# A change to a kernel

A Trainium2 kernel in Tile. Each change is traced through the code before it is run; then its result is given, and at the end why.

## The inputs

From the reference program:

~~~python
D_MODEL = 2048
BATCH = 1
SEQ = 256
DEPTH = 1
GLA_VALUE_WIDTH = D_MODEL // 2
GLA_HEADS = 4
GLA_DV = GLA_VALUE_WIDTH // GLA_HEADS
GLA_DK = GLA_DV // 2
GLA_KEY_WIDTH = GLA_HEADS * GLA_DK
GLA_GATE_RANK = 16
GLA_GATE_NORMALIZER = 16.0
HGRN_WIDTH = D_MODEL // 2
HGRN_EXPAND = 128
HGRN_HEADS = HGRN_WIDTH // HGRN_EXPAND
HGRN_DV = HGRN_WIDTH // HGRN_HEADS
CHUNK = 64
D_FF = 5504
EPS = 1e-6
SPLIT_SIZES = (
    GLA_KEY_WIDTH,
    GLA_KEY_WIDTH,
    GLA_VALUE_WIDTH,
    GLA_VALUE_WIDTH,
    GLA_GATE_RANK,
    HGRN_WIDTH,
    HGRN_WIDTH,
    HGRN_WIDTH,
    HGRN_WIDTH,
    D_MODEL,
    D_MODEL,
)
IN_WIDTH = 2 * GLA_KEY_WIDTH + 2 * GLA_VALUE_WIDTH + GLA_GATE_RANK + 4 * HGRN_WIDTH + 2 * D_MODEL
kernel_name = "hybrid_gla_hgrn2_macaron_sandwich"
_drawn_inputs = setup_inputs
def setup_inputs(seed: int = 0) -> dict:
    key = jax.random.key(seed)
    ks = jax.random.split(key, 24)
    def dense(k, shape, fan_in):
        return jax.random.normal(k, shape, jnp.float32) * (fan_in ** -0.5)
    def gain(k, shape):
        return 1.0 + 0.05 * jax.random.normal(k, shape, jnp.float32)
    return {
        "x": jax.random.normal(ks[0], (BATCH, SEQ, D_MODEL), jnp.float32),
        "ffn1_pre_norm": gain(ks[1], (DEPTH, D_MODEL)),
        "ffn1_w_gate": dense(ks[2], (DEPTH, D_MODEL, D_FF), D_MODEL),
        "ffn1_w_up": dense(ks[3], (DEPTH, D_MODEL, D_FF), D_MODEL),
        "ffn1_w_down": dense(ks[4], (DEPTH, D_FF, D_MODEL), D_FF),
        "ffn1_post_norm": gain(ks[5], (DEPTH, D_MODEL)),
        "mix_pre_norm": gain(ks[6], (DEPTH, D_MODEL)),
        "w_in": dense(ks[7], (DEPTH, D_MODEL, IN_WIDTH), D_MODEL),
        "gla_w_gk_up": dense(ks[8], (DEPTH, GLA_GATE_RANK, GLA_KEY_WIDTH), GLA_GATE_RANK),
        "gla_b_gk": 0.02 * jax.random.normal(ks[9], (DEPTH, GLA_KEY_WIDTH), jnp.float32),
        "gla_norm": gain(ks[10], (DEPTH, GLA_DV)),
        "hgrn_lb_logits": 0.1 * jax.random.normal(ks[11], (DEPTH + 1, HGRN_WIDTH), jnp.float32),
        "hgrn_norm": gain(ks[12], (DEPTH, HGRN_DV)),
        "w_branch_gla": dense(ks[13], (DEPTH, GLA_VALUE_WIDTH, D_MODEL), GLA_VALUE_WIDTH),
        "w_branch_hgrn": dense(ks[14], (DEPTH, HGRN_WIDTH, D_MODEL), HGRN_WIDTH),
        "b_branch_gates": 0.02 * jax.random.normal(ks[15], (DEPTH, 2, D_MODEL), jnp.float32),
        "w_out": dense(ks[16], (DEPTH, D_MODEL, D_MODEL), D_MODEL),
        "mix_post_norm": gain(ks[17], (DEPTH, D_MODEL)),
        "ffn2_pre_norm": gain(ks[18], (DEPTH, D_MODEL)),
        "ffn2_w_gate": dense(ks[19], (DEPTH, D_MODEL, D_FF), D_MODEL),
        "ffn2_w_up": dense(ks[20], (DEPTH, D_MODEL, D_FF), D_MODEL),
        "ffn2_w_down": dense(ks[21], (DEPTH, D_FF, D_MODEL), D_FF),
        "ffn2_post_norm": gain(ks[22], (DEPTH, D_MODEL)),
    }
def setup_inputs(seed=0):
    import zlib
    import numpy as np
    out = dict(_drawn_inputs(seed))
    spreads = {}
    factors = {'gla_b_gk': 8.0, 'hgrn_lb_logits': 8.0, 'b_branch_gates': 8.0, 'ffn2_post_norm': 3.583}
    for name, (base, spread) in spreads.items():
        noise = np.random.default_rng([zlib.crc32(name.encode()), seed]).standard_normal(out[name].shape)
        drawn = base * np.exp(spread * noise) if base else spread * noise
        out[name] = __import__('jax').numpy.asarray(drawn.astype(out[name].dtype))
    for name, factor in factors.items():
        out[name] = (out[name] * factor).astype(out[name].dtype)
    return out
~~~

## The kernel

This version passes the check below. Parts that the changes do not touch are left out, as marked.

~~~python
from contextlib import ExitStack
import concourse.bass as bass
import concourse.tile as tile
from concourse import mybir
from concourse._compat import with_exitstack
F32 = mybir.dt.float32
F32R = mybir.dt.float32r
BF16 = mybir.dt.bfloat16
U8 = mybir.dt.uint8
AF = mybir.ActivationFunctionType
ALU = mybir.AluOpType
AX = mybir.AxisListType
P = 128
D = 2048
NT = 2
KT = D // P
DFF = 5504
FKT = DFF // P
EPS = 1e-6
CB = 512
GATE_NORMALIZER = 16.0
LEVELS = (1, 2, 4, 8, 16, 32, 64)
TAIL = 4
LINE = 256
RW = -(-2 * (16 + CB) * 4 // LINE) * LINE // 4
STEPS = ((3, 2, 2, 2), (6, 2, 2, 2))
RING = 5
AHEAD = 3
SUMS = (1, 3, 4, 6)
O_GQ, O_GK, O_GV, O_GO, O_CODE = 0, 512, 1024, 2048, 3072
O_HQ, O_HF, O_HI, O_HO, O_ZG, O_ZH = 3088, 4112, 5136, 6160, 7184, 9232
class Side:
    def __init__(self):
        self.light, self.heavy, self.due = [], [], False
    def _step(self, queue, g):
        try:
            next(g)
        except StopIteration:
            queue.remove(g)
    def spawn(self, g):
        self.light.append(g)
        self._step(self.light, g)
    def pump(self):
        for g in list(self.light):
            self._step(self.light, g)
        self.due = len(self.heavy) < 2 or not self.due
        if self.due:
            for g in self.heavy[:2]:
                self._step(self.heavy, g)
    def flush(self):
        while self.light:
            for g in list(self.light):
                self._step(self.light, g)
    def until(self, ready):
        while not ready():
            self.pump()
@with_exitstack
def kernel_body(ctx: ExitStack, tc: tile.TileContext, a: dict, out: bass.AP):
    nc = tc.nc
    side = Side()
    const = ctx.enter_context(tc.tile_pool(name="const", bufs=1))
    hpool = ctx.enter_context(tc.tile_pool(name="hpool", bufs=1))
    tpool = ctx.enter_context(tc.tile_pool(name="tpool", bufs=1))
    ring = ctx.enter_context(tc.tile_pool(name="ring", bufs=RING))
    rows = ctx.enter_context(tc.tile_pool(name="rows", bufs=3))
    small = ctx.enter_context(tc.tile_pool(name="small", bufs=4))
    work = ctx.enter_context(tc.tile_pool(name="work", bufs=2))
    psum = ctx.enter_context(tc.tile_pool(name="psum", bufs=8, space=bass.MemoryType.PSUM))
    uid, last = [0], [None]
    def nm(s):
        uid[0] += 1
        return f"{s}_{uid[0]}"
    def ps_tile(s="ps"):
        return psum.tile([P, CB], F32, tag="ps", name=nm(s))
    h = [[hpool.tile([P, CB], F32, name=f"h{t}_{n}") for n in range(4)] for t in range(NT)]
    nhalf = const.tile([P, 4], F32, name="nhalf")
    nc.vector.memset(nhalf, -0.5)
    warm = const.tile([P, 1], F32, name="warm")
    wcol = const.tile([P, KT], F32, name="wcol")
    ident = const.tile([P, P], F32, name="ident")
    nc.scalar.dma_start(ident, a["c_ident"])
    small.tile([P, 32], F32, tag="fill", name="fill", bufs=1)
    def ring_alloc(w):
        hi, lo = [ring.tile([P, RW], F32R, tag=s, name=nm(s))[:, :2 * w]
                  .rearrange("p (i c) -> p i c", i=2) for s in ("whi", "wlo")]
        return [(hi, lo)]
    def wload(src: bass.AP, w: int, apart=False):
        raw = ring.tile([P, RW], F32, tag="raw", name=nm("raw"))[:, :2 * w].rearrange(
            "p (i c) -> p i c", i=2)
        for i in range(2) if apart else [slice(0, 2)]:
            nc.sync.dma_start(raw[:, i, :], src[:, i, :])
        return raw, apart
    def wchunk(src: bass.AP, w: int, alloc=ring_alloc, raw=None):
        raw, apart = raw or wload(src, w)
        parts = alloc(w)
        if len(parts) == 1:
            hi, lo = parts[0]
            for i in range(2) if apart else [slice(0, 2)]:
                split_into(hi[:, i, :], lo[:, i, :], raw[:, i, :])
            return [(hi[:, i, :], lo[:, i, :]) for i in range(2)]
        for i, (hi, lo) in enumerate(parts):
            split_into(hi, lo, raw[:, i, :])
        return parts
    def split_into(hi, lo, src):
        last[0] = nc.scalar.activation(hi, src, AF.Copy)
        nc.vector.tensor_tensor(lo, src, hi.bitcast(F32), op=ALU.subtract)
    def mm3(ps, x, w, start, stop):
        (xhi, xlo), (whi, wlo) = x, w
        nc.tensor.matmul(ps, lhsT=xhi, rhs=whi, start=start, stop=False)
        nc.tensor.matmul(ps, lhsT=xlo, rhs=whi, start=False, stop=False)
        nc.tensor.matmul(ps, lhsT=xhi, rhs=wlo, start=False, stop=stop)
    def gemm_block(w_dram, c0, w, lhs, nkt=KT, held=None, raws=(), ready=()):
        raws, ready = list(raws), list(ready)
        nb = -(-w // CB)
        pss = [[ps_tile(f"mm{t}") for _ in range(nb)] for t in range(NT)]
        def chunk(k0, alloc):
            if ready:
                return ready.pop(0)
            raw = raws.pop(0) if raws else None
            return wchunk(w_dram[k0 * P:(k0 + 2) * P, c0:c0 + w].rearrange("(k p) c -> p k c", p=P),
                          w, alloc, raw)
        def mm(t, k0, parts):
            for i, part in enumerate(parts):
                kt = k0 + i
                x = lhs(t, kt)
                for j, ps in enumerate(pss[t]):
                    sl = slice(j * (w // nb), (j + 1) * (w // nb))
                    mm3(ps[:, :w // nb], x, (part[0][:, sl], part[1][:, sl]),
                        kt == 0, kt == nkt - 1)
# ... lines 130 to 146 left out
    def operand_sums(x, new_part, out):
        yield
        n = len(SUMS)
        groups = [(slice(2 * u0, 2 * u1 + 1, 2 * (u1 - u0)), slice(g, g + 2))
                  for g, (u0, u1) in zip(range(0, n, 2), zip(SUMS[::2], SUMS[1::2]))]
        free = []
        def view():
            if not free:
                t = row_tile("sums")
                free.extend(t[:, i, :n * P].rearrange("p (k c) -> p k c", c=P) for i in range(3))
            return free.pop(0)
        ab = []
        for t in range(NT):
            for i in range(2):
                ab.append(view())
                for k, g in groups:
                    k = slice(k.start + i, k.stop + i, k.step)
                    nc.vector.tensor_tensor(ab[-1][:, g, :], x[0][t][:, k, :].bitcast(F32),
                                            x[1][t][:, k, :].bitcast(F32), op=ALU.add)
                yield
        a11, a12, a21, a22 = ab
        d, s2, s3, s4 = [view() for _ in range(4)]
        nc.vector.tensor_tensor(d, a22, a21, op=ALU.subtract)
        nc.vector.scalar_tensor_tensor(s2, d, -1.0, a11, op0=ALU.mult, op1=ALU.subtract)
        yield
        nc.vector.tensor_tensor(s3, a11, a21, op=ALU.subtract)
        nc.vector.tensor_tensor(s4, a12, s2, op=ALU.add)
        for name, s in (("d", d), ("s2", s2), ("s3", s3), ("s4", s4)):
            yield
            hi, lo = [new_part(i).rearrange("p i c -> p (i c)")[:, :n * P]
                      .rearrange("p (k c) -> p k c", c=P) for i in range(2)]
            split_into(hi, lo, s)
            out[name] = hi, lo
    def gemm_pair(ws, c0, w, lhs, sums, ready):
        c = [[ps_tile(f"c{t}{i}") for i in range(2)] for t in range(NT)]
        p = {}
        begun = set()
        nu = KT // 2
        def part(name, u):
            hi, lo = sums[name]
            i = SUMS.index(u)
            return hi[:, i, :], lo[:, i, :]
        def product(ps, x, wp, key, stop=False):
            mm3(ps[:, :w], x, wp, key not in begun, stop)
            begun.add(key)
        def block(i, kt):
            return ws[i][kt * P:(kt + 1) * P, c0:c0 + w]
        def load(i, k0, c0=c0, w=w):
            return wload(ws[i][k0 * P:(k0 + 2) * P, c0:c0 + w].rearrange("(k p) c -> p k c", p=P), w)
        def split(i, k0, c0=c0, w=w):
            return wchunk(None, w, raw=load(i, k0, c0, w))
        def add(o, x, y, op=ALU.add):
            nc.vector.tensor_tensor(o, x, y, op=op)
        for u in range(nu):
            k0 = 2 * u
            last_sum = u == SUMS[-1]
            if u not in SUMS:
                if u or not ready:
                    ready = [split(0, k0)] + ([split(1, k0)] if u == nu - 1 else [])
                if u == nu - 1:
                    p1, p5, p6, p7 = [p[s][:, :w] for s in ("p1", "p5", "p6", "p7")]
                    t0, t1 = row_tile("psum"), row_tile("psum")
                    r00, ru, r10 = [t0[:, i, :w] for i in range(3)]
                    r01, r11 = [t1[:, i, :w] for i in range(2)]
                    nc.scalar.copy(r00, p1)
                    add(ru, r00, p6)
                    add(r10, ru, p7)
                    add(t1[:, 0:2, :w], t0[:, 1:3, :w],
                        p5.unsqueeze(1).broadcast_to([P, 2, w]))
                for i in range(2):
                    parts = ready.pop(0) if ready else split(i, k0)
                    for t in range(NT):
                        for j in range(2):
                            product(c[t][i], lhs(t, k0 + j), parts[j], (t, i),
                                    u == nu - 1 and j == 1)
                    side.pump()
                continue
            ra, rb = [ring.tile([P, RW], F32, tag="raw", name=nm("raw"))[:, :2 * w]
                      .rearrange("p (i c) -> p i c", i=2) for _ in range(2)]
            wsum, hi, lo = [row_tile(n, d)[:, :, :w] for n, d in
                            (("wsum", F32), ("wsumh", F32R), ("wsuml", F32R))]
            nc.sync.dma_start(ra[:, 0, :], block(0, k0))
            nc.sync.dma_start(ra[:, 1, :], block(1, k0 + 1))
            for i in range(2):
                nc.sync.dma_start(wsum[:, i, :], block(1, k0))
                nc.gpsimd.dma_start(wsum[:, i, :], block(i, k0 + i), accum_op=ALU.add)
            nc.sync.dma_start(rb[:, 1, :], block(0, k0 + 1))
            first = wchunk(None, w, raw=(ra, False))
            add(rb[:, 0, :], wsum[:, 0, :], ra[:, 1, :])
            add(wsum[:, 2, :], rb[:, 0, :], rb[:, 1, :])
            second = wchunk(None, w, raw=(rb, False))
            split_into(hi, lo, wsum)
            third = [(hi[:, i, :], lo[:, i, :]) for i in range(3)]
            if not p:
                for name in ("p1", "p6", "p5", "p7"):
                    p[name] = ps_tile(name)
            product(p["p1"], lhs(0, k0), first[0], "p1", last_sum)
            product(c[0][1], part("s4", u), first[1], (0, 1))
            product(c[0][0], lhs(0, k0 + 1), second[1], (0, 0))
            side.pump()
            product(p["p6"], part("s2", u), second[0], "p6", last_sum)
            product(p["p5"], part("d", u), third[0], "p5", last_sum)
            product(p["p7"], part("s3", u), third[1], "p7", last_sum)
            product(c[1][0], lhs(1, k0 + 1), third[2], (1, 0))
            side.pump()
# ... lines 252 to 254 left out
        for (t, i), x, op in (((0, 0), r00, ALU.add), ((1, 0), r10, ALU.add),
                              ((0, 1), r01, ALU.subtract), ((1, 1), r11, ALU.subtract)):
            add(c[t][i][:, :w], c[t][i][:, :w], x, op)
        return *[[c[t][i] for t in range(NT)] for i in range(2)], ready
    def row_tile(s, dt=F32):
        return rows.tile([P, 3, CB], dt, tag="row", name=nm(s))
    def load_bcast(t, name, n, after):
        with tc.issue_after(after.ins):
            nc.scalar.dma_start(t, a[name][:, n * CB:(n + 1) * CB].broadcast_to([P, CB]))
    def rstd(ss, n, width, tag):
        v = small.tile([P, width], F32, tag=f"{tag}v", name=nm("v"))
        nc.gpsimd.tensor_scalar(v, ss, 1.0 / n, EPS, op0=ALU.mult, op1=ALU.add)
        r = small.tile([P, width], F32, tag=f"{tag}r", name=nm("r"))
        nc.gpsimd.tensor_tensor(r, v, nhalf[:, :width], op=ALU.pow)
        return r
    def transpose4(dst_ps, src, n=4):
        for i in range(n):
            nc.tensor.transpose(dst_ps[:, i * P:(i + 1) * P], src[:, i * P:(i + 1) * P], ident)
    def tiles4(x):
        return x.rearrange("p (k c) -> p k c", c=P)
    def new_xT():
        x = [None] * NT, [None] * NT, [0] * NT
        for t in range(NT):
            alloc_xT(x, t)
        return x
    def alloc_xT(x, t):
        for part, s in zip(x, ("xhi", "xlo")):
            part[t] = tpool.tile([P, KT, P], F32R, tag=f"{s}{t}", name=nm(f"{s}{t}"))
    def lhs_of(x):
        def lhs(t, kt):
            side.until(lambda: x[2][t] > kt)
            return x[0][t][:, kt, :], x[1][t][:, kt, :]
        return lhs
    def to_T(x, t, n, src):
        ps = ps_tile()
        transpose4(ps, src)
        sl = slice(4 * n, 4 * n + 4)
        split_into(x[0][t][:, sl, :], x[1][t][:, sl, :], tiles4(ps))
        x[2][t] = 4 * n + 4
    def rstd4(ss, scale, tag):
        c = 1.0 / (D * scale * scale)
        v = small.tile([P, 4], F32, tag=f"{tag}v", name=nm("v"))
        nc.gpsimd.tensor_tensor(v[:, 0:1], ss[:, 0:1], ss[:, 1:2], op=ALU.add)
        nc.gpsimd.tensor_tensor(v[:, 1:2], v[:, 0:1], ss[:, 2:3], op=ALU.add)
        nc.gpsimd.tensor_scalar(v[:, 2:3], v[:, 1:2], c, EPS / (scale * scale),
                                op0=ALU.mult, op1=ALU.add)
        nc.gpsimd.tensor_scalar(v[:, 3:4], ss[:, 3:4], c, v[:, 2:3], op0=ALU.mult, op1=ALU.add)
        r = small.tile([P, 1], F32, tag=f"{tag}r", name=nm("r"))
        nc.gpsimd.tensor_tensor(r, v[:, 3:4], nhalf[:, :1], op=ALU.pow)
        return r
    def square(src, ss, n):
        sq = work.tile([P, CB], BF16, tag="sq", name=nm("sq"), bufs=1)
        nc.scalar.activation(sq, src, AF.Square, accum_out=ss[:, n:n + 1])
    def first_norm(x, rs, wcol):
        ss = [small.tile([P, 4], F32, tag="ss2", name=nm("ss2")) for _ in range(NT)]
        def piece(t, n):
            ps = ps_tile()
            transpose4(ps, h[t][n])
            for k in range(4 * n, 4 * n + 4):
                hi, lo, src = x[0][t][:, k, :], x[1][t][:, k, :], ps[:, k % 4 * P:(k % 4 + 1) * P]
                w = wcol[:, k:k + 1]
                nc.scalar.activation(hi, src, AF.Copy, scale=w)
                nc.vector.scalar_tensor_tensor(lo, src, w, hi.bitcast(F32),
                                               op0=ALU.mult, op1=ALU.subtract)
            x[2][t] = 4 * n + 4
        def squares(*tns):
            for t, n in tns:
                square(h[t][n], ss[t], n)
# ... lines 323 to 339 left out
    def out_proj(w_dram, nkt, lhs, post, scale, pre, homes, following):
        acc = [[None] * 4 for _ in range(NT)]
        wpost, wpre, free = [], [], []
        nxt, rs, ready = ([None] * NT, [None] * NT, [0] * NT), [None, None], []
        def load(kt, hf, alloc=ring_alloc):
            return wchunk(w_dram[kt * P:(kt + 1) * P, hf * 1024:(hf + 1) * 1024]
                          .rearrange("p (n c) -> p n c", n=2), CB, alloc)
        def mm(t, n, kt, parts):
            if acc[t][n] is None:
                acc[t][n] = ps_tile(f"acc{t}{n}")
            mm3(acc[t][n], lhs(t, kt), parts[n % 2], kt == 0, kt == nkt - 1)
        order = [(kt, hf) for hf in range(2) for kt in range(2)]
        order += [(kt, hf) for kt in range(2, nkt - TAIL) for hf in range(2)]
        for i, (kt, hf) in enumerate(order):
# ... lines 354 to 358 left out
                        t3 = row_tile("row")
# ... lines 360 to 367 left out
        tail = [[(kt, load(kt, hf, homes[hf * TAIL + i]))
                 for i, kt in enumerate(range(nkt - TAIL, nkt))] for hf in range(2)]
        def finish(t, ss):
            r1 = rstd4(ss, scale, "n1")
            def settle(n):
                nc.vector.scalar_tensor_tensor(h[t][n], acc[t][n], r1, h[t][n],
                                               op0=ALU.mult, op1=ALU.add)
            if pre is None:
                for n in range(4):
                    settle(n)
                    eng = nc.sync if n % 2 else nc.scalar
                    eng.dma_start(out[t * P:(t + 1) * P, n * CB:(n + 1) * CB], h[t][n])
                return
            ss2 = small.tile([P, 4], F32, tag="ss2", name=nm("ss2"))
            alloc_xT(nxt, t)
            us = []
            def ahead(n):
                settle(n)
                u = work.tile([P, CB], F32, tag="tmp", name=nm("u"), bufs=3)
                nc.vector.tensor_tensor(u, h[t][n], wpre[n], op=ALU.mult)
                us.append(u)
            ahead(0)
            ahead(1)
            for n, steps in enumerate(STEPS[t]):
                for _ in range(steps):
                    yield
                to_T(nxt, t, n, us[n])
                if n < 2:
                    ahead(n + 2)
                else:
                    for m in (2 * n - 4, 2 * n - 3):
                        square(h[t][m], ss2, m)
            rs[t] = rstd4(ss2, 1.0, f"n2{t}")
        for t in range(NT):
            ss = small.tile([P, 4], F32, tag="ss", name=nm("ss"))
# ... lines 403 to 412 left out
            side.spawn(finish(t, ss))
        return nxt, rs, ready
    def ffn(pre, x, rs, post, pre_next, begin=None, ready=(), following=None):
        with ExitStack() as fctx:
            fwork = fctx.enter_context(tc.tile_pool(name=nm("fwork"), bufs=2, reuse_waits="tile"))
            fpool = fctx.enter_context(tc.tile_pool(name=nm("fpool"), bufs=1, reuse_waits="tile"))
            raws = begin() if begin else ()
            def held(w):
                hi, lo = [fpool.tile([P, 2, w], F32R, tag="hT", name=nm("held"), bufs=11)
                          for _ in range(2)]
                return [(hi, lo)]
            xl = lhs_of(x)
            hT, sums = [], {}
            def new_part(i):
                s = ("hkhi", "hklo")[i]
                return fwork.tile([P, 2, NT * P], F32R, tag=s, name=nm(s), bufs=4)
            def finish(t, f0, w, u, s):
                hn = fwork.tile([P, CB], F32, tag="hn", name=nm("hn"))
                nc.vector.scalar_tensor_tensor(hn[:, :w], u[:, :w], rs[t], s[:, :w],
                                               op0=ALU.mult, op1=ALU.mult)
                yield
                tp = ps_tile()
                transpose4(tp, hn, w // P)
                nc.scalar.activation(hT[f0 // CB][:, :w // P, t * P:(t + 1) * P],
                                     tiles4(tp[:, :w]), AF.Copy)
            for f0 in range(0, DFF, CB):
# ... lines 439 to 447 left out
                for t in range(NT):
                    st = fwork.tile([P, CB], F32, tag="silu", name=nm("silu"))
# ... lines 450 to 454 left out
                hT.append(fpool.tile([P, 4, NT * P], F32, tag="hT", name=nm("hT"), bufs=11))
                for t in range(NT):
                    side.spawn(finish(t, f0, w, u[t], s[t]))
            parts = {}
            def lhs(t, kt):
                g2 = kt // 2
                if g2 not in parts:
                    n = min(2, FKT - g2 * 2)
                    hi, lo = new_part(0), new_part(1)
                    c = g2 % 2 * 2
                    split_into(hi[:, :n, :], lo[:, :n, :], hT[g2 // 2][:, c:c + n, :])
                    parts[g2] = hi, lo
                hi, lo = parts[g2]
                return hi[:, kt % 2, t * P:(t + 1) * P], lo[:, kt % 2, t * P:(t + 1) * P]
            def in_x(i):
                def alloc(w):
                    s = ("xhi1", "xlo1")[i]
                    t = tpool.tile([P, KT, P], F32R, tag=s, name=nm("held"))
                    v = t.rearrange("p k c -> p (k c)").rearrange("p (s i c) -> p s i c", s=2, i=2)
                    return [(v[:, 0], v[:, 1])]
                return alloc
            homes = [in_x(0), in_x(1)] + [ring_alloc] * 2 + [held] * 4
            return out_proj(a[pre + "_w_down"], FKT, lhs, post, 0.5, pre_next, homes, following)
    def mixer(x, rs, ready, following):
        xl = lhs_of(x)
        w_in = a["w_in"]
        with ExitStack() as mctx:
            mp = mctx.enter_context(tc.tile_pool(name="mp", bufs=1, reuse_waits="tile"))
            mp.tile([P, 56], F32, name="mfill")
            b2 = mctx.enter_context(tc.tile_pool(name="b2", bufs=1, reuse_waits="tile"))
            oT, state = {}, {}
            def blk(s, dt=F32):
                return b2.tile([P, CB], dt, tag="b", name=nm(s), bufs=30)
            def held(w):
                return [(blk("held", F32R), blk("held", F32R)) for _ in range(2)]
            q = gemm_block(w_in, O_GQ, CB, xl, held=held, ready=ready)
            diag = mp.tile([P, P], U8, name="diag")
# ... lines 492 to 496 left out
            masks = mp.tile([P, masked, 4, 64], U8, name="masks")
# ... lines 498 to 506 left out
            lb = mp.tile([P, 8], F32, name="lb")
            lc = mp.tile([P, 8], F32, name="lc")
            lm = mp.tile([P, 8], F32, name="lm")
# ... lines 510 to 520 left out
            gnorm = mp.tile([P, 256], F32, name="gnorm")
            nc.scalar.dma_start(gnorm, a["gla_norm"].broadcast_to([P, 256]))
            hnorm = mp.tile([P, P], F32, name="hnorm")
            nc.scalar.dma_start(hnorm, a["hgrn_norm"].broadcast_to([P, P]))
            gk = mp.tile([17, CB], F32, name="gk")
# ... lines 526 to 528 left out
            for t in range(NT):
                r = mp.tile([P, 1], F32, name=f"rq{t}")
                nc.vector.tensor_scalar_mul(r, rs[t], float(P) ** -0.5)
                rq.append(r)
            def transposed(src, dst):
                yield
                tp = ps_tile()
                transpose4(tp, src)
                nc.scalar.copy(dst, tp)
            def scaled(ps, sc, s):
                dst = blk(s)
                nc.scalar.activation(dst, ps, AF.Copy, scale=sc)
                return dst
            def silu(ps, r, sg):
                nc.scalar.activation(sg, ps, AF.Sigmoid, scale=r)
                nc.vector.scalar_tensor_tensor(sg, ps, r, sg, op0=ALU.mult, op1=ALU.mult)
                return sg
            def gate(ps, r, normw, width, s):
                sg = silu(ps, r, blk(s))
                v = sg.rearrange("p (h c) -> p h c", c=width)
                nc.vector.tensor_tensor(
                    v, v, normw.unsqueeze(1).broadcast_to([P, CB // width, width]), op=ALU.mult)
                return sg
            def spawn_T(srcs, s):
                dsts = []
                for src in srcs:
                    dsts.append(blk(s))
                    side.spawn(transposed(src, dsts[-1]))
                return dsts
            def attention(t, qT, kT, fT, vs, gates, dv, br, b0):
# ... lines 559 to 571 left out
                    def halves(x):
                        v = x.rearrange("p (b s c) -> p b s c", s=2, c=c)
                        return v[:, :, 0, :], v[:, :, 1, :]
# ... lines 575 to 621 left out
                for b in range(nb):
# ... lines 623 to 644 left out
                    ss = small.tile([P, hpb], F32, tag="oss", name=nm("oss"))
# ... lines 646 to 662 left out
            def o_lhs(br):
                def lhs(t, kt):
                    hi, lo = oT[br, t, kt // 4]
                    return hi[:, kt % 4, :], lo[:, kt % 4, :]
                return lhs
            def branch_gate(off, row, n):
                bt = blk("bg")
                nc.scalar.dma_start(
                    bt, a["b_branch_gates"][row:row + 1, n * CB:(n + 1) * CB].broadcast_to([P, CB]))
                z = gemm_block(w_in, off + n * CB, CB, xl)
                sz = []
                for t in range(NT):
                    s = blk("sz")
                    nc.vector.scalar_tensor_tensor(s, z[t], rs[t], bt, op0=ALU.mult, op1=ALU.add)
                    nc.scalar.activation(s, s, AF.Sigmoid)
                    sz.append(s)
                return sz
# ... lines 680 to 778 left out
            def merge(t, n, b):
                s, m = szs[n][t], ms[n][t]
                nc.vector.tensor_tensor(s, b, s, op=ALU.mult)
                nc.vector.tensor_tensor(m, m, s, op=ALU.add)
                yield
                to_T(mT, t, n, m)
# ... lines 785 to 792 left out
    wrow = work.tile([P, CB], F32, tag="tmp", name="wrow", bufs=3)[:KT, :P]
    nc.scalar.dma_start(wrow, a["ffn1_pre_norm"][0].rearrange("(k p) -> k p", p=P))
    x, rs = new_xT(), [None, None]
    def begin():
        raws = []
        def load_h(*ns):
            for n in ns:
                for t in range(NT):
                    nc.sync.dma_start(h[t][n], a["x"][t * P:(t + 1) * P, n * CB:(n + 1) * CB])
        def load_w(*cs):
            for c in cs:
                raws.append(wload(a["ffn1_w_gate"][2 * c * P:2 * (c + 1) * P, :CB]
                                  .rearrange("(k p) c -> p k c", p=P), CB, apart=c == 0))
# ... lines 806 to 812 left out
        idle = work.tile([P, CB], F32R, tag="tmp", name="idle", bufs=3)
        nc.gpsimd.memset(idle.bitcast(F32), 0.0)
        ps = ps_tile()
        for _ in range(7):
# ... lines 817 to 822 left out
    def first_of(w_dram, c0):
        def chunk(i):
            return wchunk(w_dram[2 * i * P:2 * (i + 1) * P, c0:c0 + CB]
                          .rearrange("(k p) c -> p k c", p=P), CB)
        return chunk
    x, rs, ready = ffn("ffn1", x, rs, "ffn1_post_norm", "mix_pre_norm", begin,
                       following=first_of(a["w_in"], O_GQ))
    x, rs, ready = mixer(x, rs, ready, first_of(a["ffn2_w_gate"], 0))
    ffn("ffn2", x, rs, "ffn2_post_norm", None, ready=ready)
    side.flush()
_ROWS = ["ffn1_pre_norm", "ffn1_post_norm", "mix_pre_norm", "gla_b_gk", "gla_norm", "hgrn_norm",
         "mix_post_norm", "ffn2_pre_norm", "ffn2_post_norm", "hgrn_lb_logits"]
_MATS = ["x", "ffn1_w_gate", "ffn1_w_up", "ffn1_w_down", "w_in", "gla_w_gk_up", "w_branch_gla",
         "w_branch_hgrn", "b_branch_gates", "w_out", "ffn2_w_gate", "ffn2_w_up", "ffn2_w_down"]
def _constants():
    import numpy as np
    i = np.arange(P)
    masks = []
    for c in [c for c in LEVELS if c < 32]:
        right = i[i % (2 * c) >= c]
        masks.append(np.equal.outer(i // (2 * c), right // (2 * c)) & (i % (2 * c) < c)[:, None])
    return {"c_ident": np.eye(P, dtype=np.float32), "c_masks": np.stack(masks).astype(np.float32)}
def kernel(**inputs):
# ... lines 846 to 858 left out
    for name, v in given.items():
        arrays[f"in_{name}_dram"] = v
        args[name] = nc.dram_tensor(f"in_{name}_dram", v.shape, _mybir.dt.from_np(v.dtype),
                                    kind="ExternalInput").ap()
    shape = tuple(inputs["x"].shape)
    o = nc.dram_tensor("out_0_dram", shape[1:], _mybir.dt.from_np(_np.dtype("float32")),
# ... lines 865 to 870 left out
~~~

## The check

Each version is built for the chip and then run in the instruction-level simulator with its race detector on. The run must end, and the outputs must be finite and agree with the reference within bounds. A version can fail by a data race, a semaphore race, a deadlock, NaN or inf, wrong values, a read of memory that it has not written, or a refusal by the build. The simulator fills memory that was never written with NaN and refuses most reads of bytes that still belong to an earlier tile. Tile gives a tile its slot at its first write; tiles of one tag take their slots in the order in which the code first writes them, while other ready work may be reordered; a deadlock over slots is found when the kernel is built.

## Change 1, to the kernel above

~~~diff
--- before.py
+++ after.py
@@ -26,7 +26,9 @@
 STEPS = ((3, 2, 2, 2), (6, 2, 2, 2))
 RING = 5
 AHEAD = 3
-SUMS = (1, 3, 4, 6)
+SUMS = (2, 4, 6)
+DSUMS = (3, 6, 9, 12, 15)
+DTAIL = 7
 O_GQ, O_GK, O_GV, O_GO, O_CODE = 0, 512, 1024, 2048, 3072
 O_HQ, O_HF, O_HI, O_HO, O_ZG, O_ZH = 3088, 4112, 5136, 6160, 7184, 9232
 class Side:
@@ -144,11 +146,14 @@
                 side.pump()
             side.flush()
         return pss if nb > 1 else [ps[0] for ps in pss]
+    def four_sums(a11, a12, a21, a22, d, s2, s3, s4):
+        nc.vector.tensor_tensor(d, a22, a21, op=ALU.subtract)
+        nc.vector.scalar_tensor_tensor(s2, d, -1.0, a11, op0=ALU.mult, op1=ALU.subtract)
+        nc.vector.tensor_tensor(s3, a11, a21, op=ALU.subtract)
+        nc.vector.tensor_tensor(s4, a12, s2, op=ALU.add)
     def operand_sums(x, new_part, out):
         yield
         n = len(SUMS)
-        groups = [(slice(2 * u0, 2 * u1 + 1, 2 * (u1 - u0)), slice(g, g + 2))
-                  for g, (u0, u1) in zip(range(0, n, 2), zip(SUMS[::2], SUMS[1::2]))]
         free = []
         def view():
             if not free:
@@ -159,103 +164,108 @@
         for t in range(NT):
             for i in range(2):
                 ab.append(view())
-                for k, g in groups:
-                    k = slice(k.start + i, k.stop + i, k.step)
-                    nc.vector.tensor_tensor(ab[-1][:, g, :], x[0][t][:, k, :].bitcast(F32),
-                                            x[1][t][:, k, :].bitcast(F32), op=ALU.add)
+                k = slice(2 * SUMS[0] + i, None, 2 * (SUMS[1] - SUMS[0]))
+                nc.vector.tensor_tensor(ab[-1], x[0][t][:, k, :].bitcast(F32),
+                                        x[1][t][:, k, :].bitcast(F32), op=ALU.add)
                 yield
         a11, a12, a21, a22 = ab
         d, s2, s3, s4 = [view() for _ in range(4)]
-        nc.vector.tensor_tensor(d, a22, a21, op=ALU.subtract)
-        nc.vector.scalar_tensor_tensor(s2, d, -1.0, a11, op0=ALU.mult, op1=ALU.subtract)
-        yield
-        nc.vector.tensor_tensor(s3, a11, a21, op=ALU.subtract)
-        nc.vector.tensor_tensor(s4, a12, s2, op=ALU.add)
+        four_sums(a11, a12, a21, a22, d, s2, s3, s4)
         for name, s in (("d", d), ("s2", s2), ("s3", s3), ("s4", s4)):
             yield
             hi, lo = [new_part(i).rearrange("p i c -> p (i c)")[:, :n * P]
                       .rearrange("p (k c) -> p k c", c=P) for i in range(2)]
             split_into(hi, lo, s)
             out[name] = hi, lo
+    def add(o, x, y, op=ALU.add):
+        nc.vector.tensor_tensor(o, x, y, op=op)
+    class Blocks:
+        def __init__(self, block, w, lhs, part):
+            self.block, self.w, self.lhs, self.part = block, w, lhs, part
+            self.c = [[ps_tile(f"c{t}{i}") for i in range(2)] for t in range(NT)]
+            self.p, self.begun = {}, set()
+        def product(self, key, x, wp, stop=False):
+            ps = self.p[key] if key in self.p else self.c[key[0]][key[1]]
+            mm3(ps[:, :self.w], x, wp, key not in self.begun, stop)
+            self.begun.add(key)
+        def plain(self, kts, t, i, parts, stop=False):
+            for kt, wp in zip(kts, parts):
+                self.product((t, i), self.lhs(t, kt), wp, stop and kt == kts[-1])
+        def seven(self, u, last):
+            w, k0 = self.w, 2 * u
+            ra, rb = [ring.tile([P, RW], F32, tag="raw", name=nm("raw"))[:, :2 * w]
+                      .rearrange("p (i c) -> p i c", i=2) for _ in range(2)]
+            wsum, hi, lo = [row_tile(n, d)[:, :, :w] for n, d in
+                            (("wsum", F32), ("wsumh", F32R), ("wsuml", F32R))]
+            nc.sync.dma_start(ra[:, 0, :], self.block(0, k0))
+            nc.sync.dma_start(ra[:, 1, :], self.block(1, k0 + 1))
+            nc.sync.dma_start(rb[:, 0, :], self.block(1, k0))
+            nc.sync.dma_start(rb[:, 1, :], self.block(0, k0 + 1))
+            first = wchunk(None, w, raw=(ra, False))
+            add(wsum[:, 0:2, :], ra, rb[:, 0:1, :].broadcast_to([P, 2, w]))
+            add(rb[:, 0, :], wsum[:, 0, :], ra[:, 1, :])
+            add(wsum[:, 2, :], rb[:, 0, :], rb[:, 1, :])
+            second = wchunk(None, w, raw=(rb, False))
+            split_into(hi, lo, wsum)
+            third = [(hi[:, i, :], lo[:, i, :]) for i in range(3)]
+            if not self.p:
+                for name in ("p1", "p6", "p5", "p7"):
+                    self.p[name] = ps_tile(name)
+            self.product("p1", self.lhs(0, k0), first[0], last)
+            self.product((0, 1), self.part("s4", u), first[1])
+            self.product((0, 0), self.lhs(0, k0 + 1), second[1])
+            side.pump()
+            self.product("p6", self.part("s2", u), second[0], last)
+            self.product("p5", self.part("d", u), third[0], last)
+            self.product("p7", self.part("s3", u), third[1], last)
+            self.product((1, 0), self.lhs(1, k0 + 1), third[2])
+            side.pump()
+        def share(self):
+            w = self.w
+            p1, p5, p6, p7 = [self.p[s][:, :w] for s in ("p1", "p5", "p6", "p7")]
+            t0, t1 = row_tile("psum"), row_tile("psum")
+            r00, ru, r10 = [t0[:, i, :w] for i in range(3)]
+            nc.scalar.copy(r00, p1)
+            add(ru, r00, p6)
+            add(r10, ru, p7)
+            add(t1[:, 0:2, :w], t0[:, 1:3, :w], p5.unsqueeze(1).broadcast_to([P, 2, w]))
+            self.spare = t1[:, 2, :]
+            self.r = {(0, 0): (r00, ALU.add), (1, 0): (r10, ALU.add),
+                      (0, 1): (t1[:, 0, :w], ALU.subtract), (1, 1): (t1[:, 1, :w], ALU.subtract)}
+        def close(self, t, i):
+            c = self.c[t][i][:, :self.w]
+            add(c, c, *self.r[t, i])
     def gemm_pair(ws, c0, w, lhs, sums, ready):
-        c = [[ps_tile(f"c{t}{i}") for i in range(2)] for t in range(NT)]
-        p = {}
-        begun = set()
         nu = KT // 2
         def part(name, u):
             hi, lo = sums[name]
             i = SUMS.index(u)
             return hi[:, i, :], lo[:, i, :]
-        def product(ps, x, wp, key, stop=False):
-            mm3(ps[:, :w], x, wp, key not in begun, stop)
-            begun.add(key)
-        def block(i, kt):
-            return ws[i][kt * P:(kt + 1) * P, c0:c0 + w]
-        def load(i, k0, c0=c0, w=w):
-            return wload(ws[i][k0 * P:(k0 + 2) * P, c0:c0 + w].rearrange("(k p) c -> p k c", p=P), w)
+        b = Blocks(lambda i, kt: ws[i][kt * P:(kt + 1) * P, c0:c0 + w], w, lhs, part)
         def split(i, k0, c0=c0, w=w):
-            return wchunk(None, w, raw=load(i, k0, c0, w))
-        def add(o, x, y, op=ALU.add):
-            nc.vector.tensor_tensor(o, x, y, op=op)
+            raw = wload(ws[i][k0 * P:(k0 + 2) * P, c0:c0 + w].rearrange("(k p) c -> p k c", p=P), w)
+            return wchunk(None, w, raw=raw)
         for u in range(nu):
             k0 = 2 * u
-            last_sum = u == SUMS[-1]
-            if u not in SUMS:
-                if u or not ready:
-                    ready = [split(0, k0)] + ([split(1, k0)] if u == nu - 1 else [])
-                if u == nu - 1:
-                    p1, p5, p6, p7 = [p[s][:, :w] for s in ("p1", "p5", "p6", "p7")]
-                    t0, t1 = row_tile("psum"), row_tile("psum")
-                    r00, ru, r10 = [t0[:, i, :w] for i in range(3)]
-                    r01, r11 = [t1[:, i, :w] for i in range(2)]
-                    nc.scalar.copy(r00, p1)
-                    add(ru, r00, p6)
-                    add(r10, ru, p7)
-                    add(t1[:, 0:2, :w], t0[:, 1:3, :w],
-                        p5.unsqueeze(1).broadcast_to([P, 2, w]))
-                for i in range(2):
-                    parts = ready.pop(0) if ready else split(i, k0)
-                    for t in range(NT):
-                        for j in range(2):
-                            product(c[t][i], lhs(t, k0 + j), parts[j], (t, i),
-                                    u == nu - 1 and j == 1)
-                    side.pump()
+            if u in SUMS:
+                b.seven(u, u == SUMS[-1])
                 continue
-            ra, rb = [ring.tile([P, RW], F32, tag="raw", name=nm("raw"))[:, :2 * w]
-                      .rearrange("p (i c) -> p i c", i=2) for _ in range(2)]
-            wsum, hi, lo = [row_tile(n, d)[:, :, :w] for n, d in
-                            (("wsum", F32), ("wsumh", F32R), ("wsuml", F32R))]
-            nc.sync.dma_start(ra[:, 0, :], block(0, k0))
-            nc.sync.dma_start(ra[:, 1, :], block(1, k0 + 1))
+            if u or not ready:
+                ready = [split(0, k0)] + ([split(1, k0)] if u == nu - 1 else [])
+            if u == nu - 1:
+                b.share()
             for i in range(2):
-                nc.sync.dma_start(wsum[:, i, :], block(1, k0))
-                nc.gpsimd.dma_start(wsum[:, i, :], block(i, k0 + i), accum_op=ALU.add)
-            nc.sync.dma_start(rb[:, 1, :], block(0, k0 + 1))
-            first = wchunk(None, w, raw=(ra, False))
-            add(rb[:, 0, :], wsum[:, 0, :], ra[:, 1, :])
-            add(wsum[:, 2, :], rb[:, 0, :], rb[:, 1, :])
-            second = wchunk(None, w, raw=(rb, False))
-            split_into(hi, lo, wsum)
-            third = [(hi[:, i, :], lo[:, i, :]) for i in range(3)]
-            if not p:
-                for name in ("p1", "p6", "p5", "p7"):
-                    p[name] = ps_tile(name)
-            product(p["p1"], lhs(0, k0), first[0], "p1", last_sum)
-            product(c[0][1], part("s4", u), first[1], (0, 1))
-            product(c[0][0], lhs(0, k0 + 1), second[1], (0, 0))
-            side.pump()
-            product(p["p6"], part("s2", u), second[0], "p6", last_sum)
-            product(p["p5"], part("d", u), third[0], "p5", last_sum)
-            product(p["p7"], part("s3", u), third[1], "p7", last_sum)
-            product(c[1][0], lhs(1, k0 + 1), third[2], (1, 0))
-            side.pump()
+                parts = ready.pop(0) if ready else split(i, k0)
+                for t in range(NT):
+                    b.plain((k0, k0 + 1), t, i, parts, u == nu - 1)
+                side.pump()
         c1 = c0 + w
         if c1 < DFF:
             ready = [split(i, 0, c1, min(CB, DFF - c1)) for i in range(2)]
-        for (t, i), x, op in (((0, 0), r00, ALU.add), ((1, 0), r10, ALU.add),
-                              ((0, 1), r01, ALU.subtract), ((1, 1), r11, ALU.subtract)):
-            add(c[t][i][:, :w], c[t][i][:, :w], x, op)
-        return *[[c[t][i] for t in range(NT)] for i in range(2)], ready
+        for i in range(2):
+            for t in range(NT):
+                b.close(t, i)
+        return *[[b.c[t][i] for t in range(NT)] for i in range(2)], ready
     def row_tile(s, dt=F32):
         return rows.tile([P, 3, CB], dt, tag="row", name=nm(s))
     def load_bcast(t, name, n, after):
@@ -337,6 +347,37 @@
         squares((0, 3), (1, 3))
         for t in range(NT):
             rs[t] = rstd4(ss[t], 1.0, f"n2{t}")
+    def settled(t, acc, ss, scale, pre, wpre, nxt, rs):
+        r1 = rstd4(ss, scale, "n1")
+        def settle(n):
+            nc.vector.scalar_tensor_tensor(h[t][n], acc[t][n], r1, h[t][n],
+                                           op0=ALU.mult, op1=ALU.add)
+        if pre is None:
+            for n in range(4):
+                settle(n)
+                eng = nc.sync if n % 2 else nc.scalar
+                eng.dma_start(out[t * P:(t + 1) * P, n * CB:(n + 1) * CB], h[t][n])
+            return
+        ss2 = small.tile([P, 4], F32, tag="ss2", name=nm("ss2"))
+        alloc_xT(nxt, t)
+        us = []
+        def ahead(n):
+            settle(n)
+            u = work.tile([P, CB], F32, tag="tmp", name=nm("u"), bufs=3)
+            nc.vector.tensor_tensor(u, h[t][n], wpre[n], op=ALU.mult)
+            us.append(u)
+        ahead(0)
+        ahead(1)
+        for n, steps in enumerate(STEPS[t]):
+            for _ in range(steps):
+                yield
+            to_T(nxt, t, n, us[n])
+            if n < 2:
+                ahead(n + 2)
+            else:
+                for m in (2 * n - 4, 2 * n - 3):
+                    square(h[t][m], ss2, m)
+        rs[t] = rstd4(ss2, 1.0, f"n2{t}")
     def out_proj(w_dram, nkt, lhs, post, scale, pre, homes, following):
         acc = [[None] * 4 for _ in range(NT)]
         wpost, wpre, free = [], [], []
@@ -367,37 +408,6 @@
                 side.flush()
         tail = [[(kt, load(kt, hf, homes[hf * TAIL + i]))
                  for i, kt in enumerate(range(nkt - TAIL, nkt))] for hf in range(2)]
-        def finish(t, ss):
-            r1 = rstd4(ss, scale, "n1")
-            def settle(n):
-                nc.vector.scalar_tensor_tensor(h[t][n], acc[t][n], r1, h[t][n],
-                                               op0=ALU.mult, op1=ALU.add)
-            if pre is None:
-                for n in range(4):
-                    settle(n)
-                    eng = nc.sync if n % 2 else nc.scalar
-                    eng.dma_start(out[t * P:(t + 1) * P, n * CB:(n + 1) * CB], h[t][n])
-                return
-            ss2 = small.tile([P, 4], F32, tag="ss2", name=nm("ss2"))
-            alloc_xT(nxt, t)
-            us = []
-            def ahead(n):
-                settle(n)
-                u = work.tile([P, CB], F32, tag="tmp", name=nm("u"), bufs=3)
-                nc.vector.tensor_tensor(u, h[t][n], wpre[n], op=ALU.mult)
-                us.append(u)
-            ahead(0)
-            ahead(1)
-            for n, steps in enumerate(STEPS[t]):
-                for _ in range(steps):
-                    yield
-                to_T(nxt, t, n, us[n])
-                if n < 2:
-                    ahead(n + 2)
-                else:
-                    for m in (2 * n - 4, 2 * n - 3):
-                        square(h[t][m], ss2, m)
-            rs[t] = rstd4(ss2, 1.0, f"n2{t}")
         for t in range(NT):
             ss = small.tile([P, 4], F32, tag="ss", name=nm("ss"))
             for n in range(4):
@@ -410,7 +420,88 @@
                 if following is not None and t == 0 and n < AHEAD:
                     ready.append(following(n))
                 side.pump()
-            side.spawn(finish(t, ss))
+            side.spawn(settled(t, acc, ss, scale, pre, wpre, nxt, rs))
+        return nxt, rs, ready
+    def down_proj(w_dram, nkt, lhs, sums_of, post, pre, wpost, ys, homes, following):
+        acc = [[None] * 4 for _ in range(NT)]
+        wpre = []
+        nxt, rs, ready = ([None] * NT, [None] * NT, [0] * NT), [None, None], []
+        ss = [small.tile([P, 4], F32, tag="ss", name=nm("ss")) for _ in range(NT)]
+        parts = {}
+        def part(name, u):
+            hi, lo = parts[u]
+            i = ("d", "s2", "s3", "s4").index(name)
+            return hi[:, i, :], lo[:, i, :]
+        def split(hf, kt, alloc=ring_alloc):
+            return wchunk(w_dram[kt * P:(kt + 1) * P, hf * 1024:(hf + 1) * 1024]
+                          .rearrange("p (n c) -> p n c", n=2), CB, alloc)
+        def weigh(t, n):
+            square(acc[t][n], ss[t], n)
+            o = acc[t][n]
+            if n < 2:
+                o = ys()
+            nc.vector.tensor_tensor(o, acc[t][n], wpost[n], op=ALU.mult)
+            acc[t][n] = o
+        ahead = []
+        for hf in range(2):
+            lhs_h = lhs()
+            b = Blocks(lambda i, kt: w_dram[kt * P:(kt + 1) * P,
+                                            (2 * hf + i) * CB:(2 * hf + i + 1) * CB],
+                       CB, lhs_h, part)
+            n = nkt - DTAIL if hf else nkt
+            kt = 0
+            while kt < n:
+                u = kt // 2
+                if not hf and u + 1 in DSUMS:
+                    parts[u + 1] = sums_of(u + 1)
+                if u in DSUMS:
+                    b.seven(u, u == DSUMS[-1])
+                    kt += 2
+                    continue
+                chunk = ahead.pop(0) if ahead else split(hf, kt)
+                if kt == 2 * DSUMS[-1] + 2:
+                    ahead = [split(hf, kt + 1)]
+                    b.share()
+                if not hf and kt in (8, 9, 10, 11):
+                    load_bcast(wpost[kt - 8], post, kt - 8, last[0])
+                if hf and pre is not None and kt == 2 * DSUMS[-1] + 3:
+                    t3 = row_tile("row")
+                    wpre += [t3[:, j, :] for j in range(3)] + [b.spare]
+                    for j in range(4):
+                        nc.gpsimd.dma_start(
+                            wpre[j], a[pre][:, j * CB:(j + 1) * CB].broadcast_to([P, CB]))
+                for t in range(NT):
+                    for i in range(2):
+                        b.plain((kt,), t, i, chunk[i:i + 1], kt == nkt - 1)
+                if not hf and kt == 1:
+                    side.flush()
+                kt += 1
+            if not hf:
+                ahead = [split(1, kt) for kt in range(2)]
+                for t in range(NT):
+                    for i in range(2):
+                        b.close(t, i)
+                        acc[t][i] = b.c[t][i]
+                        weigh(t, i)
+        tail = [(kt, split(1, kt, homes[i])) for i, kt in enumerate(range(nkt - DTAIL, nkt))]
+        for key in ((0, 1), (1, 0), (1, 1)):
+            b.close(*key)
+        for t in range(NT):
+            for n in (2, 3):
+                for i, (kt, chunk) in enumerate(tail):
+                    b.plain((kt,), t, n - 2, chunk[n - 2:n - 1], kt == nkt - 1)
+                    if i % 2:
+                        side.pump()
+                    if following is not None and t == 0 and i == 3 * (n - 2):
+                        ready.append(following(len(ready)))
+                if (t, n) == (0, 2):
+                    b.close(0, 0)
+                acc[t][n] = b.c[t][n - 2]
+                weigh(t, n)
+                if following is not None and (t, n) == (0, 2):
+                    ready.append(following(len(ready)))
+                side.pump()
+            side.spawn(settled(t, acc, ss[t], 0.5, pre, wpre, nxt, rs))
         return nxt, rs, ready
     def ffn(pre, x, rs, post, pre_next, begin=None, ready=(), following=None):
         with ExitStack() as fctx:
@@ -455,26 +546,44 @@
                 hT.append(fpool.tile([P, 4, NT * P], F32, tag="hT", name=nm("hT"), bufs=11))
                 for t in range(NT):
                     side.spawn(finish(t, f0, w, u[t], s[t]))
-            parts = {}
-            def lhs(t, kt):
-                g2 = kt // 2
-                if g2 not in parts:
-                    n = min(2, FKT - g2 * 2)
-                    hi, lo = new_part(0), new_part(1)
-                    c = g2 % 2 * 2
-                    split_into(hi[:, :n, :], lo[:, :n, :], hT[g2 // 2][:, c:c + n, :])
-                    parts[g2] = hi, lo
-                hi, lo = parts[g2]
-                return hi[:, kt % 2, t * P:(t + 1) * P], lo[:, kt % 2, t * P:(t + 1) * P]
-            def in_x(i):
-                def alloc(w):
-                    s = ("xhi1", "xlo1")[i]
-                    t = tpool.tile([P, KT, P], F32R, tag=s, name=nm("held"))
-                    v = t.rearrange("p k c -> p (k c)").rearrange("p (s i c) -> p s i c", s=2, i=2)
-                    return [(v[:, 0], v[:, 1])]
-                return alloc
-            homes = [in_x(0), in_x(1)] + [ring_alloc] * 2 + [held] * 4
-            return out_proj(a[pre + "_w_down"], FKT, lhs, post, 0.5, pre_next, homes, following)
+            def lhs():
+                parts = {}
+                def get(t, kt):
+                    g2 = kt // 2
+                    if g2 not in parts:
+                        n = min(2, FKT - g2 * 2)
+                        hi, lo = new_part(0), new_part(1)
+                        c = g2 % 2 * 2
+                        split_into(hi[:, :n, :], lo[:, :n, :], hT[g2 // 2][:, c:c + n, :])
+                        parts[g2] = hi, lo
+                    hi, lo = parts[g2]
+                    return hi[:, kt % 2, t * P:(t + 1) * P], lo[:, kt % 2, t * P:(t + 1) * P]
+                return get
+            def in_x(s, dt):
+                return tpool.tile([P, 4, CB], dt, tag=s, name=nm("held"))
+            wpost = in_x("xlo1", F32)
+            places = []
+            def sums_of(u):
+                if not places:
+                    v = in_x(("xhi0", "xlo0", "xhi1")[DSUMS.index(u) // 2], F32R)
+                    places.extend((v[:, j, :], v[:, j + 1, :]) for j in (0, 2))
+                v = hT[u // 2][:, u % 2 * 2:u % 2 * 2 + 2, :]
+                s = work.tile([P, CB], F32, tag="tmp", name=nm("sums"), bufs=3)
+                sv = tiles4(s)
+                four_sums(v[:, 0, :P], v[:, 1, :P], v[:, 0, P:], v[:, 1, P:],
+                          *[sv[:, i, :] for i in range(4)])
+                hi, lo = [tiles4(x) for x in places.pop(0)]
+                split_into(hi, lo, sv)
+                return hi, lo
+            def held_x(w):
+                v = in_x("xhi1", F32R)
+                return [(v[:, 0:2, :], v[:, 2:4, :])]
+            ytags = ["hn", "hn", "silu", "silu"]
+            def ys():
+                return fwork.tile([P, CB], F32, tag=ytags.pop(), name=nm("y"))
+            return down_proj(a[pre + "_w_down"], FKT, lhs, sums_of, post, pre_next,
+                             [wpost[:, n, :] for n in range(4)], ys,
+                             [held_x] + [ring_alloc] * 2 + [held] * 4, following)
     def mixer(x, rs, ready, following):
         xl = lhs_of(x)
         w_in = a["w_in"]
~~~

### Trace

1. The diff, hunk by hunk.
   - Constants: `SUMS` becomes (2, 4, 6). `DSUMS = (3, 6, 9, 12, 15)` and `DTAIL = 7` are new.
   - `four_sums` is factored out. `operand_sums` uses one slice over `k`. It takes row tiles and tags `hkhi`/`hklo`.
   - `Blocks` holds the seven-product code: four `c` banks, four `p` banks, three row tiles per `seven`, two in `share`. The accumulating DMA becomes a DVE add.
   - `gemm_pair` is rewritten on `Blocks`.
   - `settled` is the old `finish`, moved out of `out_proj`.
   - `down_proj` is new: two column halves, each with 4+4 banks, a tail of 7 chunks, row tiles for `wpre`.
   - `ffn`: `lhs()` is made per half. `in_x`, `sums_of`, `held_x` use the `tpool` tags `xhi0`, `xlo0`, `xhi1`, `xlo1` (bufs=1). `ys` uses `hn` and `silu`.

2. `operand_sums`. `slice(2 * SUMS[0] + i, None, 2 * (SUMS[1] - SUMS[0]))` with i=0 gives 4, 8, 12, and with i=1 gives 5, 9, 13: three entries each below KT=16. The view is `[:, i, :n * P]` = 384 columns = [P,3,128]. The shapes agree. Eight views still take three row tiles, as many as `rows` has.

3. `seven`, weights. Does the DVE sum equal the old DMA sum? The old `wsum[i]` was block(1,k0) + block(i,k0+i). The new `add(wsum[:, 0:2, :], ra, rb[:, 0:1, :].broadcast_to([P, 2, w]))` has ra = [block(0,k0), block(1,k0+1)] and rb0 = block(1,k0). The pairs are the same. `rb[:, 0, :]` is then overwritten by a later DVE add, a tracked WAR on one tile. All operands are fp32 in SBUF and legal for VectorE. Closed.

4. `gemm_pair` trips. u=0 uses `ready` or splits. u=1 is plain. u=2 is the first `seven` and makes `p`. u=7 is plain: `ready` holds both splits, `share()` reads the four `p`, whose stop came at u=6, and `b.plain(..., u == nu - 1)` stops at kt=15. `close` follows. `product` looks up `self.p[key]` for names and `self.c` for (t,i) tuples. There are eight banks: four plus four. Pending transposes are pumped at u=0 before `p` is first written. Closed.

5. `settled`. The `fwork` pool closes when `ffn` returns, yet `acc[t][0]` and `acc[t][1]` live in it through `ys`. `spawn` runs the generator to its first yield, and `ahead(0)` and `ahead(1)` come before that yield, so both reads are issued inside the pool's life. For n=2, 3, `acc` is PSUM. With `pre is None` everything runs at once. `ytags` has four entries for four calls of `ys`. Closed.

6. `down_proj`, half 0, sums. The deciding lines are:
   `u = kt // 2`
   `if not hf and u + 1 in DSUMS:`
   `    parts[u + 1] = sums_of(u + 1)`
   and the plain path ends in `kt += 1`. By hand: kt=0..3 give u=0, 1; u+1 is 1 or 2, so no call. At kt=4, u=2 and 3 is in `DSUMS`: `sums_of(3)` is called. u=2 is not in `DSUMS`, so the plain path advances to kt=5. At kt=5, u is still 2 and `sums_of(3)` is called again. Nothing tests kt's parity or `parts`.

7. What does the second call take? At kt=4 `places` is empty, so `in_x("xhi0")` makes tile A and gives two places. The first is popped. At kt=5 the second is popped, and `parts[3]` now names A[2:4]. `places` is empty. The values are equal, so the duplicate is harmless in itself; the stock of places is what changes.

8. Next trip: kt=6 (u=3) runs `seven` with `parts[3]`, and kt becomes 8. kt=8, 9: u=4, no call. At kt=10, u=5 and 6 is in `DSUMS`: `places` is empty, so `in_x(("xhi0", "xlo0", "xhi1")[DSUMS.index(6) // 2])` has index 1 // 2 = 0 and again asks for "xhi0". This is tile B on a tag of `tpool`, `bufs=1`. One call per u would have put u=6 in A's second place.

9. Is A free by then? `parts` is defined once outside `for hf in range(2)`, and half 1 calls `b.seven(3, ...)`, which reads `part("s4", 3)`, `part("s2", 3)`, `part("d", 3)` and `part("s3", 3)` from A. A is therefore released only after matmuls of half 1. B's first write is the `split_into(hi, lo, sv)` of u=6 in half 0, and it needs that slot.

10. Can the scheduler get round it by reordering? Half 0's `seven(6)` multiplies `parts[6]`, which lies in B. It writes bank `p1`..`p7` sums that `share` reads at kt=32, and half 0's `c` and `p` occupy all eight banks. Half 1's u=3 products into p1, p6, p5, p7 need four further banks besides half 1's `c`, and half 0's `c` is released only after `close` and `weigh`, which depend on half 0's u=6 products. So A's release waits for half 1's u=3 matmuls, these wait for half 0's banks, these wait for the products of `parts[6]`, and those wait for B, which waits for A. The cycle closes in the data itself, not only in engine order.

11. The same happens again at u=12: `sums_of(9)` uses both places of an `xlo0` tile, and index 3 // 2 = 1 asks for `xlo0` anew. u=15 takes both places of one `xhi1` tile, without harm.

12. Remaining places: chunks. kt=8..11 are plain (u=4, 5), so all four `wpost` loads happen. kt=32 splits 33 ahead, and `share` follows u=15. Half 1 stops at n=36, and the tail is kt=36..42, seven chunks with 1+2+4 homes. `held` takes eight `hT` slots; hT[0..7] end at kt=31. The tail's lhs parts are g2=18..21, four tiles for `hkhi` bufs=4. The ring holds 2 tail chunks plus 3 from `following`, that is 5. All close.

13. `close` on (0,1), (1,0), (1,1) before the tail lets VectorE add into PSUM in an open accumulation. The Trainium skill's PSUM page says VectorE writes leave the written-bits alone, and a later matmul without `first_mm` accumulates where the bit is set. Earlier matmuls set it and `begun` keeps start=False, so the sum is right. Rows: t0, t1 and `t3` are three slots, and `b.spare` lies in t1, free of `r`. `settled` reads `wpre` before the next row tile is needed.

14. Weighing. The algebra, the tail, the banks and pool lifetimes close. The doubled call of `sums_of` is certain: it depends only on Python loop counts. It makes a second `xhi0` tile at kt=10 while the first must survive into half 1, and no schedule can satisfy that. A slot cycle of this kind is found when the kernel is built, before any value is computed. The forecast is a deadlock, first over tag `xhi0`.

Verdict before the run: it deadlocks (chance of passing: 4 in 100).

### Result

The version deadlocked.

~~~text
DeadlockException: Deadlock detected!
Tile held_898_4320 (needed by I-4326, InstActivation from kernel.py::107) is waiting for a slot of tag 'xhi0' of pool 'tpool' (bufs=1); all of that tag's slots are held by held_864_4172.
Tile whi_937_4503 (needed by I-4505, InstActivation from kernel.py::107) is waiting for a slot of tag 'whi' of pool 'ring' (bufs=5); all of that tag's slots are held by whi_914_4386, whi_916_4393, whi_921_4426, whi_926_4448, whi_931_4474.
Tile hkhi_963_4620 (needed by I-4622, InstActivation from kernel.py::107) is waiting for a slot of tag 'hkhi' of pool 'fwork_5' (bufs=4); all of that tag's slots are held by hkhi_923_4430, hkhi_933_4478, hkhi_948_4541, hkhi_953_4572.
Tile raw_960_4614 (needed by I-4615, InstDMACopy from kernel.py::93) is waiting for a slot of tag 'raw' of pool 'ring' (bufs=5); all of that tag's slots are held by raw_936_4501, raw_939_4519, raw_940_4520, raw_950_4566, raw_955_4588.
Tile wsumh_942_4522 (needed by I-4539, InstActivation from kernel.py::107) is waiting for a slot of tag 'row' of pool 'rows' (bufs=3); all of that tag's slots are held by wsum_941_4521, wsumh_912_4380, wsuml_913_4381.
Tile sums_965_4636 (needed by I-4637, InstTensorTensor from kernel.py::150) is waiting for a slot of tag 'tmp' of pool 'work' (bufs=3); all of that tag's slots are held by sums_899_4321, sums_905_4351, sums_959_4607.
Tile held_958_4606 (needed by I-4612, InstActivation from kernel.py::107) is waiting for a slot of tag 'xlo0' of pool 'tpool' (bufs=1); all of that tag's slots are held by held_928_4464.
If the tiles on a line above must be live at the same time, raise bufs= for their tag or give some of them another tag.
  line 975, in kernel: with _tile.TileContext(nc) as tc:
~~~

## Trying a fix

Steps 6 to 10 found it. `held_898`, waiting for tag `xhi0` of `tpool` (`bufs=1`), is their tile B; `held_864` is A, live into half 1. The `xlo0` line, `held_958` behind `held_928`, is step 11. Each `u` needs one `sums_of` call; guarding `parts` supplies that.

~~~diff
--- before.py
+++ after.py
@@ -453,5 +453,5 @@
             while kt < n:
                 u = kt // 2
-                if not hf and u + 1 in DSUMS:
+                if not hf and u + 1 in DSUMS and u + 1 not in parts:
                     parts[u + 1] = sums_of(u + 1)
                 if u in DSUMS:
~~~

Five calls now take five places: u=3 and 6 share one `xhi0` tile, 9 and 12 one `xlo0` tile, and 15 uses `xhi1`, free again before `held_x` is written. The other waits in the message should clear with it. The tail then stands at its limits, with 11 `hT` slots, 5 ring slots and 3 row slots. The risk left is a hidden fault there, or in the PSUM adds of `close` before the tail. Chance of passing: 79 in 100.

The patched version stopped with an error in the simulator.

~~~text
RuntimeError: Attempt to read from psum tensor c01_1065_5074 but that data is in the middle of an accumulation group. 
~~~

### A second try, on top of the first

The deadlock is gone: the first cause held, and the run now reaches a fault it hid. The simulator refuses a read of `c01_1065_5074`, most likely half 1's bank (0, 1), because its accumulation group is open. In half 1 the main loop ends at kt=35, and `stop` comes only at `kt == nkt - 1`, 42, in the tail. Between them the change's loop over `((0, 1), (1, 0), (1, 1))` calls `b.close`, whose `add(c, c, *self.r[t, i])` reads the bank. Step 13 weighed the written-bits but missed that the simulator refuses a read in an open group. Only (0, 0) is closed after its stop; half 0 and `gemm_pair` close after theirs. Each half 1 bank needs its `close` after its tail, before `weigh`. Stopping early and resuming would rest on reopening a group.

~~~diff
--- before.py
+++ after.py
@@ -485,6 +485,4 @@
                         weigh(t, i)
         tail = [(kt, split(1, kt, homes[i])) for i, kt in enumerate(range(nkt - DTAIL, nkt))]
-        for key in ((0, 1), (1, 0), (1, 1)):
-            b.close(*key)
         for t in range(NT):
             for n in (2, 3):
@@ -495,6 +493,5 @@
                     if following is not None and t == 0 and i == 3 * (n - 2):
                         ready.append(following(len(ready)))
-                if (t, n) == (0, 2):
-                    b.close(0, 0)
+                b.close(t, n - 2)
                 acc[t][n] = b.c[t][n - 2]
                 weigh(t, n)
~~~

All four half 1 banks now follow the path that (0, 0) already had: kt=42 stops the group, `close` adds `r`, and `weigh` reads the sum. The rows behind `r` live longer, but t0, t1 and `t3` fill exactly three slots, t1 is held for `b.spare` anyway, and nothing in the tail asks for another. No bank is added. The remaining risk is a later fault in the mixer or ffn2, or the numerical bounds with more seven-product steps. Chance of passing: 84 in 100.

The patched version passed the check.

The passing run confirms both repairs together: the guard ends the doubled call, and the moved `close` cures the second fault for the check, though only the checker objects to it. Neither ran on a chip. "t1 is held for `b.spare` anyway" fails in ffn2, where `pre is None`: there is neither a `t3` nor a use of `b.spare` there, so t0 and t1 fill only two of the three row slots. No other printed `close` precedes its stop.

## Why change 1 failed

From the code and the message, a slot frees only after its tile's last access, so with `bufs=1` two tiles that must be live together have no order. Before the change the sums of `hT` did not exist, and `in_x` gave each tag one tail chunk.

The second rule comes from the simulator's message: PSUM data may not be read while its accumulation group is open. The old `gemm_pair` added its shared terms after the last stop. The Trainium skill's PSUM page says that hardware allows a synchronised read of a partial sum in mid-group, so this second refusal is the check's and not a fault shown for a chip.

On a chip. The build stops while the instructions are being ordered, so no program exists and nothing reaches a chip.

The trace in hindsight. Steps 6 to 10 decided the deadlock, and step 11 foresaw its repeat on `xlo0`. Step 13 weighed the written-bits but not whether the check lets `close` read the bank while the group is still open; the second message turns on that. Step 14's count of the tail and the banks as closed fails the check on the same point. The patched version moves those adds after each stop, so its pass does not test adding in mid-group. It does run the tail, the homes and `ytags`, whose closings in steps 5 and 12 hold in the check.

To carry over. When a helper that takes from a stock of shared slots is called inside a loop, count its calls by the loop's real step against the stock, and check how long each tile is read against the buffers of its tag. Before any read of PSUM data, an add in place included, also find the matmul that stops its group, because the check refuses the read before that stop.
